# A change to a kernel

A Trainium2 kernel in Tile. Each change is traced through the code before it is run; then its result is given, and at the end why.

## The inputs

From the reference program:

~~~python
D_MODEL = 1024
BATCH = 1
SEQ = 256
DEPTH = 1
D_MIX = D_MODEL
MLSTM_HEADS = 4
MLSTM_DQK = D_MODEL // 16
MLSTM_DV = D_MODEL // 8
GDN_HEADS = 4
GDN_DK = D_MODEL // 8
GDN_DV = D_MODEL // 8
CONV_K = 4
CHUNK = 64
GATE_SOFTCAP = 15.0
ML_QK = MLSTM_HEADS * MLSTM_DQK
ML_V = MLSTM_HEADS * MLSTM_DV
GD_QK = GDN_HEADS * GDN_DK
GD_V = GDN_HEADS * GDN_DV
SPLIT_SIZES = (ML_QK, ML_QK, ML_V, ML_V, MLSTM_HEADS, MLSTM_HEADS,
               GD_QK, GD_QK, GD_V, GD_V, GDN_HEADS, GDN_HEADS)
SPLIT_OFFSETS = tuple(int(o) for o in np.cumsum(SPLIT_SIZES)[:-1])
D_IN_PROJ = int(sum(SPLIT_SIZES))
N_MEM = 256
XA_HEADS = 4
XA_DH = D_MODEL // XA_HEADS
N_EXPERTS = 32
TOP_K = 4
D_EXPERT = D_MODEL
SWIGLU_LIMIT = 7.0
SWIGLU_ALPHA = 1.702
MOE_BLOCK = 256
DEEPNORM_ALPHA = (2.0 * DEPTH) ** 0.25
DEEPNORM_BETA = (8.0 * DEPTH) ** -0.25
LN_EPS = 1e-5
NORM_EPS = 1e-6
kernel_name = 'hybrid_mlstm_gdn_memxattn_moe_deepnorm'
~~~

The reference program's inputs, by name, type and shape:

~~~text
x: float32 [1, 256, 1024]
mem: float32 [1, 256, 1024]
w_in: float32 [1, 1024, 3600]
mlstm_b_i: float32 [1, 4]
mlstm_b_f: float32 [1, 4]
mlstm_norm_w: float32 [1, 512]
gdn_conv_w: float32 [1, 4, 1536]
gdn_a_log: float32 [1, 4]
gdn_dt_bias: float32 [1, 4]
gdn_norm_w: float32 [1, 128]
w_out: float32 [1, 1024, 1024]
ln1_g: float32 [1, 1024]
ln1_b: float32 [1, 1024]
xa_wq: float32 [1, 1024, 1024]
xa_wk: float32 [1, 1024, 1024]
xa_wv: float32 [1, 1024, 1024]
xa_wo: float32 [1, 1024, 1024]
ln2_g: float32 [1, 1024]
ln2_b: float32 [1, 1024]
router_w: float32 [1, 1024, 32]
router_b: float32 [1, 32]
exp_w_gu: float32 [1, 32, 1024, 2048]
exp_b_gu: float32 [1, 32, 2048]
exp_w_down: float32 [1, 32, 1024, 1024]
exp_b_down: float32 [1, 32, 1024]
ln3_g: float32 [1, 1024]
ln3_b: float32 [1, 1024]
~~~

## The kernel

This version passes the check below. Parts that the changes do not touch are left out, as marked.

~~~python
import math
from contextlib import ExitStack
import concourse.bass as bass
import concourse.tile as tile
from concourse import mybir
from concourse.masks import make_identity
from concourse._compat import with_exitstack
F32 = mybir.dt.float32
F32R = mybir.dt.float32r
BF16 = mybir.dt.bfloat16
I32 = mybir.dt.int32
U32 = mybir.dt.uint32
AF = mybir.ActivationFunctionType
ALU = mybir.AluOpType
AX = mybir.AxisListType
P = 128
D = 1024
KT = 8
T = 256
NH = 4
NE = 32
SLOTS = 64
ALPHA = 2.0 ** 0.25
LN_EPS = 1e-5
NORM_EPS = 1e-6
BIG = 1.0e30
OFF = 10000.0
RSQRT_MAGIC = 1597463007.0
C_MLQ, C_MLK, C_MLV, C_MLO = 0, 256, 512, 1024
C_IF, C_GQ, C_GK, C_GV, C_GZ, C_BA = 1536, 1544, 2056, 2568, 3080, 3592
ORDER = "gk0 mv0 gk1 mk0 mq0 gq0 gv0 mo0 mv1 gv1 gz0 gq1 mo1 gz1"
N_WARM3 = 5
RINGS = (6, 3, 6, 5)
WARM = 10
EARLY = 3
SLOTS2 = ("mth", "mtl", "kTh", "kTl", "vmh", "vml")
class Lanes:
    def __init__(self):
        self.now, self.lanes = 0.0, []
    def add(self, gen, delay=0.0):
        self.lanes.append([self.now + delay, gen])
    def run(self, main):
        blocked = None
        while True:
            lane = next((l for l in self.lanes if l[0] <= self.now), None)
            if lane is not None:
                self.step(lane)
            elif blocked is None or blocked():
                blocked = None
                try:
                    got = next(main)
                except StopIteration:
                    return
                if callable(got):
                    blocked = got
                else:
                    self.now += got
            else:
                self.now = min(l[0] for l in self.lanes)
    def step(self, lane):
        try:
            busy, later = next(lane[1])
            self.now += busy
            lane[0] = self.now + later
        except StopIteration:
            self.lanes.remove(lane)
    def drain(self):
        while self.lanes:
            lane = min(self.lanes, key=lambda l: l[0])
            self.now = max(self.now, lane[0])
            self.step(lane)
class Engines:
    def __init__(self, tc):
        self.tc, self.nc, self.ordered = tc, tc.nc, set()
    def __getattr__(self, n):
        e = getattr(self.nc, n)
        return InOrder(self.tc, e) if n in self.ordered else e
class InOrder:
    def __init__(self, tc, eng):
        self.tc, self.eng = tc, eng
    def __getattr__(self, n):
        f = getattr(self.eng, n)
        return lambda *a, **k: self.tc.keep_in_program_order(f(*a, **k))
@with_exitstack
def kernel_body(
    ctx: ExitStack,
    tc: tile.TileContext,
    x, x_t, mem_t, w_in, small, mlstm_norm_w, gdn_norm_w, w_out, ln1_g, ln1_b, xa_wq, xa_wk, xa_wv, xa_wo, ln2_g, ln2_b, ln2_c,
    router_w, router_b, exp_w_gu, exp_b_gu, exp_w_down, exp_b_down, ln3_g, ln3_b,
    out,
    dbg=None,
    n_experts=NE,
    slots=SLOTS,
):
    nc = Engines(tc)
    nc.ordered = {"gpsimd"}
    dbg = dbg or {}
    cst = ctx.enter_context(tc.tile_pool(name="cst", bufs=1, side="left"))
    psp = ctx.enter_context(tc.tile_pool(name="psp", bufs=1, space=bass.MemoryType.PSUM))
    def psum(name):
        return psp.tile([P, 512], F32, tag="tr", name=name, bufs=2)
    def tap(name, ap, sl):
        if name in dbg:
            nc.sync.dma_start(dbg[name][sl], ap)
    ident = cst.tile([P, P], F32, tag="ident", name="ident")
    make_identity(nc, ident)
    rings = [ctx.enter_context(tc.tile_pool(name="ring0", bufs=RINGS[0], side="left"))]
    taken2 = []
    def chunk(name, r=0):
        if r == 2:
            taken2.append(name)
            return at([P, 2048], SLOTS2[(len(taken2) - 1) % 6], name=name)
        return rings[r].tile([P, 2048], F32, tag=f"w{r}", name=name)
    com = ctx.enter_context(tc.tile_pool(name="com", bufs=1, side="left"))
    cw_s = ExitStack()
    cw = cw_s.enter_context(tc.tile_pool(name="cw", bufs=1, side="left"))
    mix_s = ExitStack()
    mix = mix_s.enter_context(tc.tile_pool(name="mix", bufs=1, side="right"))
    def ct(shape, tag, dtype=F32, name=None, bufs=None):
        return com.tile(shape, dtype, tag=tag, name=name or tag, bufs=bufs)
    def wt(shape, tag, dtype=F32, name=None, bufs=None):
        return cw.tile(shape, dtype, tag=tag, name=name or tag, bufs=bufs)
    def ft(shape, tag, dtype=F32, name=None, bufs=None):
        return mix.tile(shape, dtype, tag=tag, name=name or tag, bufs=bufs)
# ... lines 125 to 128 left out
    xs = (ct([P, KT, T], "xth", F32R), ct([P, KT, T], "xtl", F32R))
    xt_in = chunk("xt_in").rearrange("p (k t) -> p k t", k=KT)
    for q in range(4):
        nc.sync.dma_start(xt_in[:, 2 * q:2 * q + 2, :], x_t[q * 256:q * 256 + 256, :].rearrange("(k p) t -> p k t", p=P))
    sml = ft([P, 178], "sml")
    junk0 = ft([P, 1], "junk0")
# ... lines 135 to 146 left out
    class Block:
        def __init__(self, src, c0, name, then=None, rows=None):
            self.src, self.c0, self.name, self.then, self.rows = src, c0, name, then, rows
        def load(self):
            if self.rows is not None:
                self.tv = chunk(self.name).rearrange("p (k c) -> p k c", k=4)
                nc.sync.dma_start(self.tv, self.src[0, self.rows * 512:self.rows * 512 + 512, self.c0:self.c0 + 512]
                                  .rearrange("(k p) c -> p k c", p=P))
                self.parts = [None, None]
                return
            self.tv = chunk(self.name).rearrange("p (k c) -> p k c", k=KT)
            for ks in [slice(k, k + 2) for k in (0, 2, 4, 6)] if self.name == "gk0" else (slice(0, KT),):
                nc.sync.dma_start(self.tv[:, ks, :],
                                  self.src[0, ks.start * P:ks.stop * P, self.c0:self.c0 + 256].rearrange("(k p) c -> p k c", p=P))
            if self.then is not None:
                self.then()
            self.parts = [None, None]
        def split(self, hf):
# ... lines 165 to 167 left out
            hi, lo = both[:, 0], both[:, 1]
            eng = nc.gpsimd if self.name in pool_split and hf == 1 else nc.vector
            for ks in (slice(0, 2), slice(2, 4)) if self.name == "gk0" else (slice(0, 4),):
                src = self.tv[:, hf * 4:hf * 4 + 4][:, ks] if self.rows is None else self.tv[:, :, hf * 256:hf * 256 + 256]
                i = nc.scalar.activation(hi[:, ks], src, AF.Copy)
                j = eng.tensor_sub(lo[:, ks], src, hi[:, ks])
                if self.name == "gk0":
                    pin(i)
# ... lines 176 to 179 left out
    def products(pieces):
# ... lines 181 to 185 left out
        def ahead(i):
            n = blocks.index(pieces[min(i, len(pieces) - 1)]["blk"])
            while loaded[0] < len(blocks) and loaded[0] <= n + RINGS[0] - 2:
                blocks[loaded[0]].load()
                loaded[0] += 1
            while cut[0] < len(pieces) and cut[0] <= i + (2 if i else 1):
                pieces[cut[0]]["blk"].split(pieces[cut[0]]["part"])
                cut[0] += 1
        for n, p in enumerate(pieces):
            blk, hf, fresh = p["blk"], p["hf"], False
            if p["ready"] is not None and not p["ready"]():
                ahead(n - 1)
# ... lines 198 to 204 left out
            for j in p["js"]:
                o = ps[:, j * T:j * T + T]
                js = slice(j * P, j * P + P)
                for k4 in range(4):
                    k = hf * 4 + k4
                    kx = k if blk.rows is None else k4
                    if p["feat"]:
                        a = (wh[:, k4, js], wl[:, k4, js], xh[:, kx, :], xl[:, kx, :])
                    else:
                        a = (xh[:, kx, js], xl[:, kx, js], wh[:, k4, :], wl[:, k4, :])
                    nc.tensor.matmul(o, a[0], a[2], start=fresh, stop=False, skip_group_check=True)
                    fresh = False
                    nc.tensor.matmul(o, a[0], a[3], start=False, stop=False, skip_group_check=True)
                    nc.tensor.matmul(o, a[1], a[2], start=False, stop=(k == KT - 1), skip_group_check=True)
                    if p["fine"]:
                        yield 0.32
# ... lines 221 to 224 left out
    def pp(name):
        return psp.tile([P, 512], F32, tag="pp", name=name, bufs=2)
    def sv(name):
        return psp.tile([P, 512], F32, tag="sv", name=name, bufs=4)
    def transpose_split(src, c, xs, bank=psum, qs=(0, 1), later=0.0):
        for q in qs:
            ps = bank("ps_tr")
            pv = ps.rearrange("p (k t) -> p k t", k=4)
            for i in range(4):
                k = q * 4 + i
                nc.tensor.transpose(pv[:, i, :], src[:, k * P:k * P + P], ident)
            nc.scalar.activation(xs[0][:, q * 4:q * 4 + 4, c * P:c * P + P], pv, AF.Copy)
            nc.vector.tensor_sub(xs[1][:, q * 4:q * 4 + 4, c * P:c * P + P], pv,
                                 xs[0][:, q * 4:q * 4 + 4, c * P:c * P + P])
            yield 0.86, later
    def xs_pair(tag="xt"):
        return (ct([P, KT, T], tag + "h", F32R), ct([P, KT, T], tag + "l", F32R))
    def rsqrt(o, a, t):
        nc.vector.tensor_scalar(t.bitcast(I32), a.bitcast(I32), 1, None, ALU.logical_shift_right)
        nc.vector.tensor_scalar(o.bitcast(I32), t.bitcast(I32), -1.0, RSQRT_MAGIC, ALU.mult, ALU.add)
        for _ in range(3):
            nc.vector.tensor_tensor(t, o, o, ALU.mult)
            nc.vector.scalar_tensor_tensor(t, a, -0.5, t, ALU.mult, ALU.mult)
            nc.vector.scalar_tensor_tensor(o, t, 1.5, o, ALU.add, ALU.mult)
    def rsqrt_from(o, a, s, t):
        nc.vector.reciprocal(o, s)
        nc.vector.tensor_tensor(t, o, o, ALU.mult)
        nc.vector.scalar_tensor_tensor(t, a, -0.5, t, ALU.mult, ALU.mult)
        nc.vector.scalar_tensor_tensor(o, t, 1.5, o, ALU.add, ALU.mult)
    def v4(a):
        return a.rearrange("p (h s) -> p h s", h=NH)
    def bc2(m):
        return m.unsqueeze(1).to_broadcast([P, 2, P])
    def bc4(m):
        return m.unsqueeze(1).to_broadcast([P, NH, P])
    done = set()
    def wait(*flags):
        while not all(f in done for f in flags):
            yield 0.0, 0.4
# ... lines 264 to 290 left out
    RA = ft([64, T], "RA")
    RD = ft([64, T], "RD")
    RB = ft([32, T], "RB")
    RC = ft([64, P], "RC")
# ... lines 295 to 305 left out
    for _ in range(WARM):
# ... lines 307 to 389 left out
    def conv_silu(ps, blk, o):
        y = ft([P, T], "cv_y", bufs=2)
        s = ft([P, T], "cv_s", bufs=2)
        nc.scalar.activation(y, ps, AF.Copy, scale=convw[:, 3, blk:blk + 1])
        for sh in range(1, 4):
            nc.vector.scalar_tensor_tensor(y[:, sh:T], ps[:, 0:T - sh], convw[:, 3 - sh, blk:blk + 1], y[:, sh:T],
                                           ALU.mult, ALU.add)
        nc.scalar.activation(s, y, AF.Tanh)
        nc.vector.scalar_tensor_tensor(o, s, 1.0, y, ALU.add, ALU.mult)
# ... lines 399 to 538 left out
    XY = [(ft([P, 2, 2, P], f"X{c}"), ft([P, 2, 2, P], f"Y{c}")) for c in range(2)]
    def solve_start():
        for c in range(2):
            for t in XY[c]:
                yield 0.0, 2.4
                nc.gpsimd.tensor_copy(t.rearrange("p a r s -> p (a r) s"), bc4(ident))
    def solve(c):
        nn = Nm[c]
        X, Y = XY[c]
        def diag(t, lv, pr=None):
            b = 2 ** lv
            n = P // (2 * b)
            v = t[:, 0, 0, :] if pr is None else t[:, 0, pr, :]
            part = list(v.ap[0])
            return bass.AP(tensor=v.tensor, offset=v.offset,
                           ap=[part, [2 * b, n if pr is not None else 2 * n], [2 * P + b, 2], [1, b]])
        def packed(ps, lv):
            return ps.rearrange("p (m two b) -> p m two b", two=2, b=2 ** lv)
# ... lines 557 to 597 left out
    def um(c, h):
        return XY[c][h % 2][:, 1, h // 2, :]
# ... lines 600 to 604 left out
    pin(nc.scalar.dma_start(mnw, mlstm_norm_w.to_broadcast([P, 512])))
    def head_out(c, po_h, dn, gate, col0, hs, flags):
        k = len(hs)
        ss = ft([P, 4], "ho_s", bufs=2)
# ... lines 609 to 686 left out
    def post_mt(dst, sc, flag):
        def lane(ps):
            nc.scalar.activation(dst.rearrange("p j t -> p (j t)"), ps, AF.Copy, scale=sc)
            yield 0.0, 0.6
            done.add(flag)
        return lane
    def post_mv(j):
        def lane(ps):
            for c in range(2):
                nc.scalar.activation(mv[c][:, 2 * j:2 * j + 2, 0:P],
                                     ps[:, c * T:c * T + T].rearrange("p (h d) -> p h d", h=2), AF.Copy)
            yield 0.0, 0.6
            done.add(f"mv{j}")
        return lane
    def post_mo(j):
        def lane(ps):
            js = slice(j * 256, j * 256 + 256)
            nc.gpsimd.tensor_scalar(mnw[:, js], mnw[:, js], 0.5, None, ALU.mult)
            for c in range(2):
                nc.scalar.activation(og[c][:, js], ps[:, c * T:c * T + T], AF.Tanh, scale=0.5)
                nc.vector.scalar_tensor_tensor(og[c][:, js], og[c][:, js], 1.0, mnw[:, js], ALU.add, ALU.mult)
            yield 0.0, 1.0
            done.add(f"mo{j}")
        return lane
# ... lines 711 to 754 left out
    def mixed_transposed(q, flags):
        for c in range(2):
            yield from wait(*[(f, c) for f in flags])
            if not ms:
                ms.append(rings[0].tile([P, KT, T], F32R, tag="w0", name="msh"))
                ms.append(msl)
            yield from transpose_split(mixed[c], c, ms, qs=(q,))
        yield 0.0, 0.6
        done.add(("mixed", q))
# ... lines 764 to 772 left out
    def piece(blk, hf, xs_, feat, after=(), ready=None, bank=pp, js=(0, 1)):
        jobs.append(dict(blk=blk, hf=hf, part=hf, key=blk, xs=xs_, feat=feat, after=after, ready=ready, bank=bank, js=js,
                         fine=False))
    def job(src, c0, name, xs_, feat, post, ready=None, then=None, bank=pp):
        blk = Block(src, c0, name, then)
        piece(blk, 0, xs_, feat, ready=ready, bank=bank)
        piece(blk, 1, xs_, feat, (post,))
# ... lines 780 to 790 left out
    for i, n in enumerate(ORDER.split()):
        c0, feat, post = of_x[n]
        job(w_in, c0 + int(n[2]) * 256, n, lambda: xs, feat, post,
            then=(lambda: nc.sync.dma_start(x2d, x[0].rearrange("(c p) f -> p c f", p=P))) if i == 7 else None)
    def bcast(src, tag):
        t = ct([P, D], tag)
        pin(nc.scalar.dma_start(t, src.to_broadcast([P, D])))
        return t
    def post_res(j, st, cs=(0, 1)):
        def lane(ps):
            js = slice(j * 256, j * 256 + 256)
            for c in cs:
                nc.vector.scalar_tensor_tensor(x_sb[c][:, js], x_sb[c][:, js], ALPHA, ps[:, c * T:c * T + T], ALU.mult, ALU.add)
                nc.vector.bn_stats(st[:, c, j, :], x_sb[c][:, js])
                done.add(("res", id(st), j, c))
            yield 0.0, 0.7 * len(cs)
        return lane
# ... lines 808 to 837 left out
    rings.append(ctx.enter_context(tc.tile_pool(name="ring1", bufs=RINGS[1], side="right", reuse_waits="tile")))
    rings.append(None)
    att = ctx.enter_context(tc.tile_pool(name="att", bufs=1, side="right", reuse_waits="tile"))
    def at(shape, tag, dtype=F32, name=None, bufs=None):
        return att.tile(shape, dtype, tag=tag, name=name or tag, bufs=bufs)
# ... lines 843 to 848 left out
    slot_of = [1] * RINGS[1] + [0] * EARLY + [2, 2, 2, 2, 0, 2, 2, 0, 0] + [3] * RINGS[3]
    weights, n_loaded, last_load = {}, [0], []
    def gu_src(e, k):
        return exp_w_gu[0, e, k * P:k * P + P, :]
    def prefetch(n):
        while n_loaded[0] < min(n, len(loads)):
            kind, e, i = loads[n_loaded[0]]
            t = chunk(f"{kind}{e}_{i}", slot_of[n_loaded[0] % len(slot_of)])
            n_loaded[0] += 1
            weights[kind, e, i] = t
            if kind == "gu":
                nc.sync.dma_start(t, gu_src(e, i))
            elif e < n_experts - 2:
                nc.sync.dma_start(t.rearrange("p (k f) -> p k f", k=2),
                                  exp_w_down[0, e, i * 256:i * 256 + 256, :].rearrange("(k p) f -> p k f", p=P))
            else:
                tv = t.rearrange("p (o k f) -> p o k f", o=2, k=KT)
                src = exp_w_down[0, e].rearrange("(k p) (o f) -> p o k f", p=P, o=2)[:, :, :, i * P:i * P + P]
                for ks in (slice(0, 4), slice(4, 8)) if (e, i) == (n_experts - 1, 3) else (slice(0, KT),):
                    for o in range(2):
                        last_load[:] = [nc.sync.dma_start(tv[:, o, ks], src[:, o, ks])]
# ... lines 870 to 882 left out
    def x1_transposed():
        for c in range(2):
            yield from wait(("x1", c))
            tap("x1", x_sb[c], slice(c * P, c * P + P))
            if c == 0:
                xs1.extend(xs_pair())
            yield from transpose_split(x_sb[c], c, xs1, later=0.8)
        yield 0.0, 0.6
        done.add("x1t")
    def in_parts(parts, ps):
        nc.scalar.activation(parts[0], ps, AF.Copy)
        nc.vector.tensor_sub(parts[1], ps, parts[0])
    def product_in_parts(o, a, b, start, stop):
        for i, (u, v) in enumerate(((0, 0), (0, 1), (1, 0))):
            nc.tensor.matmul(o, a[u], b[v], start=start and i == 0, stop=stop and i == 2)
    def post_km(j):
        def lane(ps):
            in_parts([a[:, 2 * j:2 * j + 2, :].rearrange("p j t -> p (j t)") for a in kTm], ps)
            yield 0.0, 0.6
            done.add(f"km{j}")
        return lane
    def post_vm(j):
        def lane(ps):
            in_parts([a[:, :, j * 256:j * 256 + 256] for a in vm], ps.rearrange("p (c t) -> p c t", c=2))
            yield 0.0, 0.6
            done.add(f"vm{j}")
        return lane
# ... lines 910 to 971 left out
    def piece_xo(hf, j, c=None):
        js = (0, 1) if c is None else (c,)
        ready = (lambda: all(f"o{h}" in done for h in (2 * hf, 2 * hf + 1)))
        jobs.append(dict(blk=wxo[hf][j // 2], hf=hf, part=j % 2, key=("wxo", j), xs=lambda: oth[hf], feat=False,
                         after=(post_res(j, st2, js),) if hf else (), ready=ready, bank=pp if j < 2 else sv, js=js, fine=True))
# ... lines 977 to 984 left out
        for src, tag in ((ln2_g, "lng"), (ln2_b, "lnb")):
# ... lines 986 to 1003 left out
    rw = at([P, KT, NE], "rw")
# ... lines 1005 to 1009 left out
    iom = at([P, SLOTS], "iom")
    nc.gpsimd.iota(iom, pattern=[[1, SLOTS]], base=int(-OFF), channel_multiplier=0, allow_small_or_imprecise_dtypes=True)
    ioe = at([P, NE], "ioe")
    nc.gpsimd.iota(ioe, pattern=[[1, NE]], base=0, channel_multiplier=0, allow_small_or_imprecise_dtypes=True)
    before = at([P, P], "before")
    ones1 = at([P, 1], "ones1")
    nc.gpsimd.memset(before, 1.0)
    nc.gpsimd.memset(ones1, 1.0)
    nc.gpsimd.affine_select(before, before, pattern=[[1, P]], compare_op=ALU.is_gt, fill=0.0, base=0, channel_multiplier=-1)
    sf = at([P, 2, NE], "sf")
    v8 = at([P, 2, 8], "v8")
    lgs = []
    rank = at([P, 2, NE], "rank")
    def one_hot(name):
        return at([P, 2, T], "pT", name=name, bufs=2)[:, 0].rearrange("p (c j s) -> p c j s", c=2, j=2)
# ... lines 1025 to 1028 left out
    def router_start():
# ... lines 1030 to 1032 left out
        for i in (1, 0):
            g = rw if i == 0 else gb[:, 1].rearrange("p (k e) -> p k e", k=KT)
            nc.gpsimd.tensor_tensor(g, rw, lnc[:, i, :].unsqueeze(2).to_broadcast([P, KT, NE]), ALU.mult)
            nc.vector.tensor_reduce(part[:, i], g.rearrange("p k e -> p e k"), AX.X, ALU.add)
        yield 0.0, 4.0
        ps = sv("ps_lb")
        nc.tensor.matmul(ps[:, 0:2 * NE], ones1.to_broadcast([P, P]), part.rearrange("p i e -> p (i e)"), start=True, stop=True)
        yield 0.2, 0.2
        nc.scalar.activation(sums[:, 0], ps[:, 0:NE], AF.Copy)
        nc.vector.tensor_tensor(sums[:, 1], ps[:, NE:2 * NE], rb, ALU.add)
    def logits(c, j):
        yield from wait(("res", id(st2), j, c))
        if not pl:
            pl.extend([sv("ps_l0"), sv("ps_l1")])
        pt = psum("ps_tr")
        pv = pt[:, 0:2 * P].rearrange("p (i t) -> p i t", i=2)
        for i in range(2):
            nc.tensor.transpose(pv[:, i, :], x_sb[c][:, (2 * j + i) * P:(2 * j + i) * P + P], ident)
        nT = at([P, 2, T], "pr", name="xT", bufs=2)[:, 0].rearrange("p (i t) -> p i t", i=2)
        nc.scalar.activation(nT, pv, AF.Copy)
        yield 0.22, 0.9
        for i in range(2):
            k = 2 * j + i
            nc.tensor.matmul(pl[c][:, 0:NE], nT[:, i, :], rw[:, k, :], start=(n_l[c] == 0), stop=(n_l[c] == KT - 1))
            n_l[c] += 1
        yield 0.43, 0.0
    def norm2(c):
# ... lines 1060 to 1095 left out
        nc.vector.tensor_tensor(eq, ioe.unsqueeze(2).to_broadcast([P, NE, 4]),
                                f8[:, 0:4].unsqueeze(1).to_broadcast([P, NE, 4]), ALU.is_equal)
        nc.vector.tensor_reduce(sf[:, c], eq, AX.X, ALU.add)
        if c == 1:
# ... lines 1100 to 1102 left out
        if c == 1:
            yield from wait(("rank", 0))
        pr_ = sv("ps_r")
        if c == 1:
            nc.tensor.matmul(pr_[:, 0:NE], ones1.to_broadcast([P, P]), sf[:, 0], start=True, stop=False)
        nc.tensor.matmul(pr_[:, 0:NE], before, sf[:, c], start=(c == 0), stop=True)
        yield 0.3, 0.2
        nc.vector.scalar_tensor_tensor(rank[:, c], sf[:, c], -OFF, pr_[:, 0:NE], ALU.mult, ALU.add)
        if not oh0:
            oh0.append(one_hot("oh0"))
        nc.vector.tensor_tensor(oh0[0][:, c], iom.unsqueeze(1).to_broadcast([P, 2, SLOTS]),
                                rank[:, c, 0:2].unsqueeze(2).to_broadcast([P, 2, SLOTS]), ALU.is_equal)
        done.add(("rank", c))
        yield 0.0, 0.5
        while n_l[1] < KT:
            yield 0.0, 0.2
        if not px0:
            px0.extend([psum("ps_x0"), psum("ps_x1")])
        for q in range(2):
            gather_tile(px0[q], c, oh0[0], 4 * q, 4)
            yield 0.86, 0.0
    def keep_warm():
        ps = sv("ps_warm")
        while ("rank", 1) not in done:
            nc.tensor.matmul(ps[:, 0:P], ident, ident, start=True, stop=True)
            yield 0.21, 0.0
    def gather_tile(ps, c, oh, k0, n):
        ohc = oh[:, c].rearrange("p j s -> p (j s)") if len(oh.shape) == 4 else oh[:, c]
        pv = ps.rearrange("p (k s) -> p k s", k=n)
        for k in range(n):
            nc.tensor.matmul(pv[:, k, :], x_sb[c][:, (k0 + k) * P:(k0 + k) * P + P], ohc, start=(c == 0 and k == 0),
                             stop=(c == 1), skip_group_check=True)
    junk = at([P, 1], "junk")
    lanes.add(router_start())
# ... lines 1137 to 1142 left out
    rings.append(ctx.enter_context(tc.tile_pool(name="ring3", bufs=RINGS[3], side="left", reuse_waits="tile")))
    moe = ctx.enter_context(tc.tile_pool(name="moe", bufs=1, side="left"))
    def mt(shape, tag, dtype=F32, name=None, bufs=None):
        return moe.tile(shape, dtype, tag=tag, name=name or tag, bufs=bufs)
    prefetch(len(slot_of))
    nc.ordered = {"gpsimd", "tensor", "scalar"}
    lanes.add(keep_warm())
    lanes.drain()
    nc.ordered = {"gpsimd"}
    biases = ct([P, 2, 512], "lnb", name="biases")
    bgf = biases[:, 0]
    bdn = biases[0:64, 1]
    nc.sync.dma_start(bgf, exp_b_gu[0].rearrange("e (q f) -> (e q) f", f=512))
    for h in range(2):
        nc.sync.dma_start(bdn[h * 32:h * 32 + 32, :], exp_b_down[0, :, h * 512:h * 512 + 512])
    bgh, bgl = (at([P, 512], "pr", F32R, n, bufs=2) for n in ("bgh", "bgl"))
    nc.scalar.activation(bgh, bgf, AF.Copy)
    nc.gpsimd.tensor_sub(bgl, bgf, bgh)
    idal = at([P, P], "before", name="idal")
    nc.gpsimd.tensor_scalar(idal, ident, ALPHA, None, ALU.mult)
    xe_t = []
    def xe_of(b):
        if b == len(xe_t):
            xe_t.append(ct([P, KT, P], ("lng", "lnb")[b], name="xe"))
        return xe_t[b]
    def slots_of(banks, b):
        for q, ps in enumerate(banks):
            nc.scalar.activation(xe_of(b)[:, q * 4:q * 4 + 4, :], ps.rearrange("p (k s) -> p k s", k=4), AF.Copy)
    slots_of(px0, 0)
    G = at([P, 2, 2, NE], "eq", name="G")
    Gh = at([P, 2, NE], "sums", name="Gh")
    def expert_gates():
        ex = lgs[0]
        gs = mt([P, 2, 1], "gs")
        for c in range(2):
            nc.vector.tensor_scalar(ex[:, c], ex[:, c], v8[:, c, 0:1], None, ALU.subtract)
        nc.scalar.activation(ex, ex, AF.Exp)
        nc.vector.tensor_tensor(ex, ex, sf, ALU.mult)
        nc.vector.tensor_reduce(gs, ex, AX.X, ALU.add)
        nc.vector.reciprocal(gs, gs)
        nc.vector.tensor_tensor(G[:, :, 0, :], ex, gs.to_broadcast([P, 2, NE]), ALU.mult)
        nc.vector.tensor_scalar(Gh, G[:, :, 0, :], 0.5, None, ALU.mult)
        nc.vector.tensor_copy(G[:, :, 1, :], G[:, :, 0, :])
    def counts():
        pcn = psum("ps_cn")
        for c in range(2):
            nc.tensor.matmul(pcn[0:1, 0:NE], ones1, sf[:, c], start=(c == 0), stop=(c == 1))
        cnt = mt([1, 1], "cnt")
        cnt_i = mt([1, 1], "cnt_i", I32)
        nc.vector.tensor_reduce(cnt, pcn[0:1, 0:NE], AX.X, ALU.max)
        nc.vector.tensor_copy(cnt_i, cnt)
        return cnt_i
    acc = []
    def gates_transposed():
        pgt = psum("ps_gt")
        for c in range(2):
            nc.tensor.transpose(pgt[0:64, c * P:c * P + P], G[:, c].rearrange("p a e -> p (a e)"), ident)
        GT = at([P, T], "rw", name="GT")
        nc.vector.tensor_copy(GT[0:64], pgt[0:64, 0:T])
        return GT
    def acc_start():
        acc.extend([sv(f"acc{c}{h}") for h in range(2)] for c in range(2))
        for c in range(2):
            for h in range(2):
                pin(nc.tensor.matmul(acc[c][h], GT[h * 32:h * 32 + 32, c * P:c * P + P], bdn[h * 32:h * 32 + 32, :],
                                     start=True, stop=False, skip_group_check=True))
    def acc_residual():
        for c in range(2):
            for h in range(2):
                nc.tensor.matmul(acc[c][h], idal, x_sb[c][:, h * 512:h * 512 + 512], start=False, stop=False,
                                 skip_group_check=True)
    def gather(p, b):
        oh = one_hot("oh")
        for c in range(2):
            for j in range(2):
                nc.vector.tensor_scalar(oh[:, c, j], iom, rank[:, c, 2 * p + j:2 * p + j + 1], None, ALU.is_equal)
        banks = [psum("ps_x0"), psum("ps_x1")]
        for q in range(2):
            for c in range(2):
                gather_tile(banks[q], c, oh, 4 * q, 4)
        slots_of(banks, b)
    def scatter_weights(rk, gh, gp):
        og_ = one_hot("ohg")
        for c in range(2):
            for j in range(2):
                nc.vector.tensor_scalar(og_[:, c, j], iom, rk[c][j], gh[c][j], ALU.is_equal, ALU.mult)
        ps = psum("ps_gp")
        for c in range(2):
            nc.tensor.transpose(ps[:, c * P:c * P + P], og_[:, c].rearrange("p a s -> p (a s)"), ident)
        nc.vector.tensor_copy(gp, ps[:, 0:T])
    def weights_of(es, gp):
        return scatter_weights(*([[a[:, c, e:e + 1] for e in es] for c in range(2)] for a in (rank, Gh)), gp)
    act = []
    def gate_up(sel, xe, w, fills={}, in_order=False):
        pgu = [psp.tile([P, 512], F32, tag="pp", name=n, bufs=2) for n in ("ps_glu", "ps_lin")]
        bs = at([P, 2, T], "pT", F32R, "bs", bufs=2)[:, 0]
        nc.scalar.activation(bs.rearrange("p (q s) -> p q s", q=4), sel.unsqueeze(2).to_broadcast([P, 4, 64]), AF.Copy)
        for k in range(KT):
            for i in range(2):
                for h in range(2):
                    c0 = i * 1024 + h * 512
                    first = nc.tensor.matmul(pgu[i][h * 64:h * 64 + 64, :], xe[:, k, :], w[k][:, c0:c0 + 512],
                                             start=(k == 0), stop=False, skip_group_check=True)
                    if in_order and k == 0:
                        pin(first)
            if k in fills:
                fills[k]()
        for i in range(2):
            for n, bias in enumerate((bgh, bgl)):
                nc.tensor.matmul(pgu[i], bs[:, i * P:i * P + P], bias, start=False, stop=(n == 1), skip_group_check=True)
        if not act:
            ay = ct([P, 2, D], "xtl", name="ay")
            act.extend((ct([P, 4, 512], "xth", name="glu"), ay[:, 0].rearrange("p (j c s) -> p j c s", j=2, c=4),
                        ay[:, 1].rearrange("p (h f) -> p h f", h=2)))
        gl, th, li = (act[0][:, i, :] for i in range(3))
        nc.vector.tensor_scalar(gl, pgu[0], 7.0, None, ALU.min)
        nc.scalar.activation(th, gl, AF.Tanh, scale=0.851)
        nc.vector.tensor_scalar(li, pgu[1], 7.0, -7.0, ALU.min, ALU.max)
        nc.vector.scalar_tensor_tensor(li, li, 1.0, gl, ALU.add, ALU.mult)
        nc.vector.scalar_tensor_tensor(li, th, 1.0, li, ALU.add, ALU.mult)
    def act_transposed(b):
        ps = psum("ps_at")
        pv = ps.rearrange("p (c s) -> p c s", c=4)
        for c in range(4):
            nc.tensor.transpose(pv[:, c, :], act[0][:, 2, c * P:c * P + P], ident)
        nc.scalar.activation(act[1][:, b], pv, AF.Copy)
    def scatter_pair(gps):
        for c in range(2):
            for h in range(2):
                nc.tensor.matmul(acc[c][h], gps[h][:, c * P:c * P + P], act[2][:, h, :], start=False, stop=False,
                                 skip_group_check=True)
    def rows_of(b, h):
        return slice((h ^ b) * 64, (h ^ b) * 64 + 64)
    def down_rows(b, w, y=None):
        py = psum("ps_y")
        for kt in range(KT):
            f, c = kt // 4, kt % 4
            for h in range(2):
                nc.tensor.matmul(py[rows_of(b, h), :], act[1][:, b, c, f * 64:f * 64 + 64],
                                 w[kt // 2][:, (kt % 2) * 1024 + h * 512:(kt % 2) * 1024 + h * 512 + 512],
                                 start=(kt == 0), stop=(kt == KT - 1), skip_group_check=True)
        if y is None:
            nc.vector.tensor_copy(act[2][rows_of(b, 0), 0, :], py[rows_of(b, 0), :])
            nc.scalar.activation(act[2][rows_of(b, 1), 1, :], py[rows_of(b, 1), :], AF.Copy)
        else:
            nc.vector.tensor_copy(y, py)
    def w_of(kind, e, n):
        return [weights[kind, e, i] for i in range(n)]
    def gate_up_of(e, **kw):
        gate_up(ident[:, 4 * e:4 * e + 4], xe_t[e // 2 % 2][:, :, e % 2 * 64:e % 2 * 64 + 64], w_of("gu", e, KT), **kw)
    def rows_of_norm3(i):
        for h in range(2):
            ps = psum("ps_gb3")
            nc.tensor.matmul(ps, ident[0:4, 2 * i + h:2 * i + h + 1].to_broadcast([4, P]), act[0][0:4, 3], start=True, stop=True)
            nc.scalar.activation(gb3[:, i, h * 512:h * 512 + 512], ps, AF.Copy)
    last = n_experts - 1
    n_pairs = n_experts // 2
    def weights_half(p, i):
        if i == 0:
            gp = at([P, 2, T], "qT", name="gp")
            gps[:] = [gp[:, j] for j in range(2)]
        weights_of(((2 * p, 2 * p + 1), (2 * p + 1, 2 * p))[i], gps[i])
    gps = []
    nc.ordered = {"gpsimd", "tensor"}
    for p in range(n_pairs):
        a, b = 2 * p, 2 * p + 1
        final = p == n_pairs - 1
        prefetch(24 * (p + 2) - 2)
        if p == 1:
            for i, src in enumerate((ln3_g, ln3_b)):
                nc.sync.dma_start(act[0][2 * i:2 * i + 2, 3, :], src[0].rearrange("(h f) -> h f", h=2))
        if final:
            nc.ordered = {"gpsimd", "tensor", "vector", "scalar"}
        gate_up_of(a, in_order=p == 0)
        if p == 0:
            expert_gates()
            cnt_i = counts()
            GT = gates_transposed()
            acc_start()
            acc_residual()
            act_transposed(0)
        else:
            down_rows(1, w_of("dn", a - 1, 4))
            act_transposed(0)
            scatter_pair(gps)
        if not final:
            gate_up_of(b)
            gather(p + 1, (p + 1) % 2)
            weights_half(p, 0)
            down_rows(0, w_of("dn", a, 4))
            weights_half(p, 1)
            act_transposed(1)
        else:
            gb3 = rings[0].tile([P, 2, D], F32, tag="w0", name="gb3")
            fills = {}
            for i in range(2):
                fills[2 + i] = lambda i=i: weights_half(p, i)
                fills[4 + i] = lambda i=i: rows_of_norm3(i)
            gate_up_of(b, fills=fills)
    def down_columns(b, i):
        cs = slice(i * P, i * P + P)
        w = weights["dn", last - 1 + b, i].rearrange("p (o k f) -> p o k f", o=2, k=KT)
        rows = [rows_of(b, h) for h in range(2)]
        py = [psum("ps_y"), pp("ps_y")]
        for kt in range(KT):
            f, c = kt // 4, kt % 4
            for h in range(2):
                nc.tensor.matmul(py[h][rows[h], 0:P], act[1][:, b, c, f * 64:f * 64 + 64], w[:, h, kt, :],
                                 start=(kt == 0), stop=(kt == KT - 1), skip_group_check=True)
        nc.vector.tensor_copy(act[2][rows[0], 0, cs], py[0][rows[0], 0:P])
        nc.scalar.activation(act[2][rows[1], 1, cs], py[1][rows[1], 0:P], AF.Copy)
    def scatter_columns(i):
        cs = slice(i * P, i * P + P)
        for h in range(2):
            for c in range(2):
                nc.tensor.matmul(acc[c][h][:, cs], gps[h][:, c * P:c * P + P], act[2][:, h, cs], start=False, stop=(i == 3),
                                 skip_group_check=True)
    def stats_columns(i):
        for h in range(2):
            for c in range(2):
                nc.vector.bn_stats(st3[:, c, i * 2 + h, :], acc[c][h][:, i * P:i * P + P])
    down_columns(0, 0)
    ps = psum("ps_warm")
    for _ in range(N_WARM3):
        nc.tensor.matmul(ps[:, 0:P], ident, ident, start=True, stop=True)
    act_transposed(1)
    down_columns(1, 0)
    down_columns(0, 1)
    scatter_columns(0)
    nc.ordered = {"gpsimd"}
    taken = [slot_of[(n_loaded[0] - 1 - i) % len(slot_of)] for i in range(5)] + [0]
    spare = [r for r in range(4) for _ in range(RINGS[r] - taken.count(r))]
    def w_chunk(src, name, r):
        t = chunk(name, r)
        nc.sync.dma_start(t if len(src.shape) == 2 else t.rearrange("p (k f) -> p k f", k=2), src)
        return t
    with tc.issue_after(last_load[0].ins):
        cnt_v = nc.values_load(cnt_i, min_val=0, max_val=T)
    with tc.If(cnt_v > SLOTS):
        with tc.For_i(0, n_experts) as e:
            wg2 = [w_chunk(exp_w_gu[0, bass.ds(e, 1), k * P:k * P + P, :].rearrange("o p f -> (o p) f"), f"ov_gu{k}", spare[k])
                   for k in range(KT)]
            wd2 = [w_chunk(exp_w_down[0, bass.ds(e, 1), i * 256:i * 256 + 256, :].rearrange("o (k p) f -> p (o k) f", p=P),
                           f"ov_dn{i}", spare[KT + i]) for i in range(4)]
            rk0 = mt([P, 2], "ov_rk0")
            gh0 = mt([P, 2], "ov_gh0")
            bs0 = mt([P, 4], "ov_bs0")
            for c in range(2):
                nc.vector.tensor_copy(rk0[:, c:c + 1], rank[:, c, bass.ds(e, 1)])
                nc.vector.tensor_copy(gh0[:, c:c + 1], Gh[:, c, bass.ds(e, 1)])
            nc.vector.tensor_copy(bs0, ident[:, bass.ds(e * 4, 4)])
            for rnd in range(1, T // SLOTS):
                rk_ = mt([P, 2], "ov_rk")
                nc.vector.tensor_scalar(rk_, rk0, -float(rnd * SLOTS), None, ALU.add)
                ohr = at([P, 2, SLOTS], "before", name="ov_oh")
                ps = psum("ps_x")
                for c in range(2):
                    nc.vector.tensor_scalar(ohr[:, c], iom, rk_[:, c:c + 1], None, ALU.is_equal)
                    gather_tile(ps, c, ohr, 0, KT)
                xe2 = xe_t[n_pairs % 2][:, :, 0:64]
                nc.scalar.activation(xe2, ps.rearrange("p (k s) -> p k s", k=KT), AF.Copy)
                gp2 = at([P, T], "rw", name="ov_gp")
                scatter_weights(*([[a[:, c:c + 1]] * 2 for c in range(2)] for a in (rk_, gh0)), gp2)
                gate_up(bs0, xe2, wg2)
                act_transposed(0)
                y2 = act[0][:, 0, :]
                down_rows(0, wd2, y2)
                for c in range(2):
                    for h in range(2):
                        nc.tensor.matmul(acc[c][h], gp2[h * 64:h * 64 + 64, c * P:c * P + P], y2[h * 64:h * 64 + 64, :],
                                         start=False, stop=False, skip_group_check=True)
    st3 = act[0][:, 0, 0:96].rearrange("p (c n s) -> p c n s", c=2, n=8)
    mv3 = mt([P, 2, 2], "mv3")
    va3, rs3, rt3, nm3, nr3, sd3 = (mt([P, 2, 1], n) for n in ("va3", "rs3", "rt3", "nm3", "nr3", "sd3"))
    nc.ordered = {"gpsimd", "tensor", "vector", "scalar"}
    nc.scalar.activation(junk, eps, AF.Sqrt)
    stats_columns(0)
    for i in range(1, 4):
        if i > 1:
            down_columns(0, i)
            scatter_columns(i - 1)
            stats_columns(i - 1)
        down_columns(1, i)
    scatter_columns(3)
    stats_columns(3)
    for c in range(2):
        nc.vector.bn_aggr(mv3[:, c, :], st3[:, c].rearrange("p a b -> p (a b)"))
    nc.vector.tensor_scalar(nm3, mv3[:, :, 0:1], -1.0, None, ALU.mult)
    nc.vector.tensor_scalar(va3, mv3[:, :, 1:2], LN_EPS, None, ALU.add)
    o3 = ct([P, 2, D], "xth", name="o3")
    hs = [slice(h * 512, h * 512 + 512) for h in range(2)]
    def store(c, h):
        (nc.sync, nc.scalar)[h].dma_start(out[0, c * P:c * P + P, hs[h]], o3[:, c, hs[h]])
    nc.scalar.activation(sd3, mv3[:, :, 1:2], AF.Sqrt, bias=eps)
    for h in range(2):
        nc.scalar.activation(o3[:, 0, hs[h]], acc[0][h], AF.Identity, bias=nm3[:, 0])
        nc.gpsimd.tensor_tensor(o3[:, 0, hs[h]], o3[:, 0, hs[h]], gb3[:, 0, hs[h]], ALU.mult)
    nc.vector.scalar_tensor_tensor(o3[:, 1, hs[0]], acc[1][0], mv3[:, 1, 0:1], gb3[:, 0, hs[0]], ALU.subtract, ALU.mult)
    rsqrt_from(rs3, va3, sd3, rt3)
    nc.vector.tensor_tensor(nr3, nm3, rs3, ALU.mult)
    nc.scalar.activation(o3[:, 1, hs[1]], acc[1][1], AF.Identity, bias=nr3[:, 1], scale=rs3[:, 1])
    nc.vector.scalar_tensor_tensor(o3[:, 1, hs[0]], o3[:, 1, hs[0]], rs3[:, 1], gb3[:, 1, hs[0]], ALU.mult, ALU.add)
    store(1, 0)
# ... lines 1446 to 1452 left out
_INS = ['x', 'x_t', 'mem_t', 'w_in', 'small', 'mlstm_norm_w', 'gdn_norm_w', 'w_out', 'ln1_g', 'ln1_b', 'xa_wq',
        'xa_wk', 'xa_wv', 'xa_wo', 'ln2_g', 'ln2_b', 'ln2_c', 'router_w', 'router_b', 'exp_w_gu', 'exp_b_gu', 'exp_w_down',
        'exp_b_down', 'ln3_g', 'ln3_b']
_OUTS = [((1, 256, 1024), 'float32')]
def _layouts(inputs):
    import numpy as _np
    a = {n: _np.asarray(v) for n, v in inputs.items()}
    w = a["w_in"][0]
# ... lines 1461 to 1471 left out
def kernel(**inputs):
    import numpy as _np
    import concourse.bacc as _bacc
    import concourse.tile as _tile
    from concourse import mybir as _mybir
    from concourse.bass_utils import run_bass_kernel_spmd as _run
    nc = _bacc.Bacc("TRN2", target_bir_lowering=False, num_devices=1)
    arrays, args = {}, []
    for name, a in _layouts(inputs).items():
        arrays[f"in_{name}_dram"] = a
        args.append(nc.dram_tensor(f"in_{name}_dram", a.shape, _mybir.dt.from_np(a.dtype), kind="ExternalInput").ap())
    for i, (shape, dtype) in enumerate(_OUTS):
        dt = _mybir.dt.from_np(_np.dtype(dtype))
        args.append(nc.dram_tensor(f"out_{i}_dram", shape, dt, kind="ExternalOutput").ap())
    with _tile.TileContext(nc) as tc:
        kernel_body(tc, *args)
    r = _run(nc, [arrays], core_ids=[0])
    got = tuple(r.results[0][f"out_{i}_dram"] for i in range(len(_OUTS)))
    return got[0]
~~~

## The check

Each version is built for the chip and then run in the instruction-level simulator with its race detector on. The run must end, and the outputs must be finite and agree with the reference within bounds. A version can fail by a data race, a semaphore race, a deadlock, NaN or inf, wrong values, a read of memory that it has not written, or a refusal by the build. The simulator fills memory that was never written with NaN and refuses most reads of bytes that still belong to an earlier tile. Tile gives a tile its slot at its first write; tiles of one tag take their slots in the order in which the code first writes them, while other ready work may be reordered; a deadlock over slots is found when the kernel is built.

## Change 1, to the kernel above

~~~diff
--- before.py
+++ after.py
@@ -33,6 +33,7 @@
 RINGS = (6, 3, 6, 5)
 WARM = 10
 EARLY = 3
+OVERFLOW_AT = 11
 SLOTS2 = ("mth", "mtl", "kTh", "kTl", "vmh", "vml")
 class Lanes:
     def __init__(self):
@@ -1238,10 +1239,11 @@
         bs = at([P, 2, T], "pT", F32R, "bs", bufs=2)[:, 0]
         nc.scalar.activation(bs.rearrange("p (q s) -> p q s", q=4), sel.unsqueeze(2).to_broadcast([P, 4, 64]), AF.Copy)
         for k in range(KT):
+            wk = w(k)
             for i in range(2):
                 for h in range(2):
                     c0 = i * 1024 + h * 512
-                    first = nc.tensor.matmul(pgu[i][h * 64:h * 64 + 64, :], xe[:, k, :], w[k][:, c0:c0 + 512],
+                    first = nc.tensor.matmul(pgu[i][h * 64:h * 64 + 64, :], xe[:, k, :], wk[:, c0:c0 + 512],
                                              start=(k == 0), stop=False, skip_group_check=True)
                     if in_order and k == 0:
                         pin(first)
@@ -1277,19 +1279,20 @@
         py = psum("ps_y")
         for kt in range(KT):
             f, c = kt // 4, kt % 4
+            wk = w(kt // 2) if kt % 2 == 0 else wk
             for h in range(2):
                 nc.tensor.matmul(py[rows_of(b, h), :], act[1][:, b, c, f * 64:f * 64 + 64],
-                                 w[kt // 2][:, (kt % 2) * 1024 + h * 512:(kt % 2) * 1024 + h * 512 + 512],
+                                 wk[:, (kt % 2) * 1024 + h * 512:(kt % 2) * 1024 + h * 512 + 512],
                                  start=(kt == 0), stop=(kt == KT - 1), skip_group_check=True)
         if y is None:
             nc.vector.tensor_copy(act[2][rows_of(b, 0), 0, :], py[rows_of(b, 0), :])
             nc.scalar.activation(act[2][rows_of(b, 1), 1, :], py[rows_of(b, 1), :], AF.Copy)
         else:
             nc.vector.tensor_copy(y, py)
-    def w_of(kind, e, n):
-        return [weights[kind, e, i] for i in range(n)]
+    def w_of(kind, e):
+        return lambda i: weights[kind, e, i]
     def gate_up_of(e, **kw):
-        gate_up(ident[:, 4 * e:4 * e + 4], xe_t[e // 2 % 2][:, :, e % 2 * 64:e % 2 * 64 + 64], w_of("gu", e, KT), **kw)
+        gate_up(ident[:, 4 * e:4 * e + 4], xe_t[e // 2 % 2][:, :, e % 2 * 64:e % 2 * 64 + 64], w_of("gu", e), **kw)
     def rows_of_norm3(i):
         for h in range(2):
             ps = psum("ps_gb3")
@@ -1297,6 +1300,45 @@
             nc.scalar.activation(gb3[:, i, h * 512:h * 512 + 512], ps, AF.Copy)
     last = n_experts - 1
     n_pairs = n_experts // 2
+    def overflow(p):
+        spare = [slot_of[(n_loaded[0] + i) % len(slot_of)] for i in range(2)]
+        def w_chunk(src, name, i):
+            t = chunk(name, spare[i % 2])
+            nc.gpsimd.dma_start(t if len(src.shape) == 2 else t.rearrange("p (k f) -> p k f", k=2), src)
+            return t
+        cnt_v = nc.values_load(cnt_i, min_val=0, max_val=T)
+        with tc.If(cnt_v > SLOTS):
+            with tc.For_i(0, n_experts) as e:
+                rk0 = mt([P, 2], "ov_rk0")
+                gh0 = mt([P, 2], "ov_gh0")
+                bs0 = mt([P, 4], "ov_bs0")
+                for c in range(2):
+                    nc.vector.tensor_copy(rk0[:, c:c + 1], rank[:, c, bass.ds(e, 1)])
+                    nc.vector.tensor_copy(gh0[:, c:c + 1], Gh[:, c, bass.ds(e, 1)])
+                nc.vector.tensor_copy(bs0, ident[:, bass.ds(e * 4, 4)])
+                for rnd in range(1, T // SLOTS):
+                    rk_ = mt([P, 2], "ov_rk")
+                    nc.vector.tensor_scalar(rk_, rk0, -float(rnd * SLOTS), None, ALU.add)
+                    ohr = at([P, 2, SLOTS], "before", name="ov_oh")
+                    ps = psum("ps_x")
+                    for c in range(2):
+                        nc.vector.tensor_scalar(ohr[:, c], iom, rk_[:, c:c + 1], None, ALU.is_equal)
+                        gather_tile(ps, c, ohr, 0, KT)
+                    xe2 = xe_t[p % 2][:, :, 0:64]
+                    nc.scalar.activation(xe2, ps.rearrange("p (k s) -> p k s", k=KT), AF.Copy)
+                    gp2 = at([P, T], "rw", name="ov_gp")
+                    scatter_weights(*([[a[:, c:c + 1]] * 2 for c in range(2)] for a in (rk_, gh0)), gp2)
+                    gate_up(bs0, xe2, lambda k: w_chunk(
+                        exp_w_gu[0, bass.ds(e, 1), k * P:k * P + P, :].rearrange("o p f -> (o p) f"), f"ov_gu{k}", k))
+                    act_transposed(0)
+                    y2 = act[0][:, 0, :]
+                    down_rows(0, lambda i: w_chunk(
+                        exp_w_down[0, bass.ds(e, 1), i * 256:i * 256 + 256, :].rearrange("o (k p) f -> p (o k) f", p=P),
+                        f"ov_dn{i}", i), y2)
+                    for c in range(2):
+                        for h in range(2):
+                            nc.tensor.matmul(acc[c][h], gp2[h * 64:h * 64 + 64, c * P:c * P + P], y2[h * 64:h * 64 + 64, :],
+                                             start=False, stop=False, skip_group_check=True)
     def weights_half(p, i):
         if i == 0:
             gp = at([P, 2, T], "qT", name="gp")
@@ -1307,7 +1349,7 @@
     for p in range(n_pairs):
         a, b = 2 * p, 2 * p + 1
         final = p == n_pairs - 1
-        prefetch(24 * (p + 2) - 2)
+        prefetch(24 * (p + 2) - 2 if p != OVERFLOW_AT else 24 * p + 36)
         if p == 1:
             for i, src in enumerate((ln3_g, ln3_b)):
                 nc.sync.dma_start(act[0][2 * i:2 * i + 2, 3, :], src[0].rearrange("(h f) -> h f", h=2))
@@ -1318,20 +1360,24 @@
             expert_gates()
             cnt_i = counts()
             GT = gates_transposed()
+            gate_up_of(b, fills={1: lambda: act_transposed(0)})
             acc_start()
-            acc_residual()
-            act_transposed(0)
         else:
-            down_rows(1, w_of("dn", a - 1, 4))
+            down_rows(1, w_of("dn", a - 1))
             act_transposed(0)
             scatter_pair(gps)
         if not final:
-            gate_up_of(b)
+            if p:
+                gate_up_of(b)
             gather(p + 1, (p + 1) % 2)
             weights_half(p, 0)
-            down_rows(0, w_of("dn", a, 4))
+            down_rows(0, w_of("dn", a))
             weights_half(p, 1)
             act_transposed(1)
+            if p == 0:
+                acc_residual()
+            if p == OVERFLOW_AT:
+                overflow(p)
         else:
             gb3 = rings[0].tile([P, 2, D], F32, tag="w0", name="gb3")
             fills = {}
@@ -1369,48 +1415,6 @@
     down_columns(1, 0)
     down_columns(0, 1)
     scatter_columns(0)
-    nc.ordered = {"gpsimd"}
-    taken = [slot_of[(n_loaded[0] - 1 - i) % len(slot_of)] for i in range(5)] + [0]
-    spare = [r for r in range(4) for _ in range(RINGS[r] - taken.count(r))]
-    def w_chunk(src, name, r):
-        t = chunk(name, r)
-        nc.sync.dma_start(t if len(src.shape) == 2 else t.rearrange("p (k f) -> p k f", k=2), src)
-        return t
-    with tc.issue_after(last_load[0].ins):
-        cnt_v = nc.values_load(cnt_i, min_val=0, max_val=T)
-    with tc.If(cnt_v > SLOTS):
-        with tc.For_i(0, n_experts) as e:
-            wg2 = [w_chunk(exp_w_gu[0, bass.ds(e, 1), k * P:k * P + P, :].rearrange("o p f -> (o p) f"), f"ov_gu{k}", spare[k])
-                   for k in range(KT)]
-            wd2 = [w_chunk(exp_w_down[0, bass.ds(e, 1), i * 256:i * 256 + 256, :].rearrange("o (k p) f -> p (o k) f", p=P),
-                           f"ov_dn{i}", spare[KT + i]) for i in range(4)]
-            rk0 = mt([P, 2], "ov_rk0")
-            gh0 = mt([P, 2], "ov_gh0")
-            bs0 = mt([P, 4], "ov_bs0")
-            for c in range(2):
-                nc.vector.tensor_copy(rk0[:, c:c + 1], rank[:, c, bass.ds(e, 1)])
-                nc.vector.tensor_copy(gh0[:, c:c + 1], Gh[:, c, bass.ds(e, 1)])
-            nc.vector.tensor_copy(bs0, ident[:, bass.ds(e * 4, 4)])
-            for rnd in range(1, T // SLOTS):
-                rk_ = mt([P, 2], "ov_rk")
-                nc.vector.tensor_scalar(rk_, rk0, -float(rnd * SLOTS), None, ALU.add)
-                ohr = at([P, 2, SLOTS], "before", name="ov_oh")
-                ps = psum("ps_x")
-                for c in range(2):
-                    nc.vector.tensor_scalar(ohr[:, c], iom, rk_[:, c:c + 1], None, ALU.is_equal)
-                    gather_tile(ps, c, ohr, 0, KT)
-                xe2 = xe_t[n_pairs % 2][:, :, 0:64]
-                nc.scalar.activation(xe2, ps.rearrange("p (k s) -> p k s", k=KT), AF.Copy)
-                gp2 = at([P, T], "rw", name="ov_gp")
-                scatter_weights(*([[a[:, c:c + 1]] * 2 for c in range(2)] for a in (rk_, gh0)), gp2)
-                gate_up(bs0, xe2, wg2)
-                act_transposed(0)
-                y2 = act[0][:, 0, :]
-                down_rows(0, wd2, y2)
-                for c in range(2):
-                    for h in range(2):
-                        nc.tensor.matmul(acc[c][h], gp2[h * 64:h * 64 + 64, c * P:c * P + P], y2[h * 64:h * 64 + 64, :],
-                                         start=False, stop=False, skip_group_check=True)
     st3 = act[0][:, 0, 0:96].rearrange("p (c n s) -> p c n s", c=2, n=8)
     mv3 = mt([P, 2, 2], "mv3")
     va3, rs3, rt3, nm3, nr3, sd3 = (mt([P, 2, 1], n) for n in ("va3", "rs3", "rt3", "nm3", "nr3", "sd3"))
~~~

### Trace

1. Hunks in the diff's order.
- `OVERFLOW_AT = 11`: a constant.
- `gate_up`: weights come from a call, `wk = w(k)`; PSUM tag "pp", SBUF tag "pT".
- `down_rows`: `wk = w(kt // 2) if kt % 2 == 0 else wk`; tag "tr".
- `w_of` returns a lambda, and `gate_up_of` follows it.
- `overflow(p)`: the late If/For block becomes a function. Chunks are created at use, from two spare entries, by `nc.gpsimd.dma_start`.
- `prefetch`: at p=11 the limit is 24*11+36 = 300 instead of 310.
- p=0: gate_up of b moves before `acc_start`, with `act_transposed(0)` in its fills; `acc_residual` moves to the end of the pair.
- Calls: `gate_up_of(b)` only `if p`; `overflow(p)` at p=11.
- The old block goes, along with its `nc.ordered = {"gpsimd"}`.

2. New callables. For kt=0,1 `w(0)` is called once; for kt=2,3 `w(1)`; for kt=6,7 `w(3)`. Even kt always comes first, so `wk` is bound. The old column offset `(kt % 2) * 1024 + h * 512` is kept. In gate_up, k=0..7 gives one call each, shared by four matmuls. The normal path returns `weights[kind, e, i]`, the same tile as the list held. Each call in overflow makes one new tile, so 8+4 = 12 chunks a round.

3. Does p=0 lose expert a's activations? Trace order: gate_up(a) writes `li`, which is `act[0][:, 2]`. gate_up(b) then runs k=0, k=1 and `fills[1]`, whose transposes read `act[0][:, 2]`; only after k=7 are `gl` and `li` written for b. Tile records the reads before the writes, so `act[1][:, 0]` receives a's values. b's "pp" banks need a's two vector reads finished; these do not depend on b. `ps_at` takes a "tr" slot after `ps_cn` and `ps_gt`, which are evacuated by vector work already traced. The in-order tensor stream holds no cycle here.

4. The p=0 accumulators and shared tags. `biases` has tag "lnb" with one buffer, and `xe_of(1)` has the same tag. The last read of `bdn` is in `acc_start`; `gather(1, 1)`, which first writes xe_t[1], is traced after it. `idal` (tag "before") is read by the moved `acc_residual`; the next tile on "before" is `ohr`, at p=11. `GT` (tag "rw") is read in `acc_start`; `gp2` follows at p=11. `acc_start` uses `start=True` over each whole bank, and `acc_residual` uses `start=False` later in program order, with tensor in `nc.ordered`. The first `scatter_pair` comes at p=1. The Trainium skill's PSUM page says a matmul without first_mm adds where the bit is set; each `acc_start` matmul covers all 512 columns, so the sum survives the move.

5. Ring occupancy at p=11. `slot_of` has 3 + 3 + 9 + 5 = 20 entries. The order in `loads` is in left-out lines. Counting is still possible: consumption through p=11 covers gate/up of experts 0..23 and down of experts 0..22, that is 24*8 + 23*4 = 284 chunks. If `loads` follows the order of use, or groups each pair with the last down weights at its end, the live loads at overflow are 284..299: 16 chunks, positions 4..19. Free are positions 0..3. `spare` is `slot_of[300 % 20]` and `slot_of[301 % 20]`, both ring 1, whose three positions 0, 1, 2 last held loads 280..282, already consumed.

6. Could a load traced before the If need a slot freed only after it? The last, 299, reuses position 19 from load 279, consumed in pair 11. The reduced limit 300 is what secures this: under the old limit, 304 would need the slot of 284, a down chunk of expert 23 read at p=12. With 300 every pending load can be placed before the block.

7. Ring 1 in the loop. Round 1: gu0, gu1, gu2 take three slots; gu3 waits for the four matmuls of gu0, and so on; dn0 waits for gu5. Each round takes 12, an iteration 36. The DMA for chunk k depends only on matmuls of chunk k-3, earlier in the tensor order. `gpsimd` is in order, but the only gpsimd instructions in the block are these DMAs. No cycle. After the loop, load 300 takes ring 1 in trace order.

8. Is a DMA from gpsimd legal? Source and tile are both float32; the shapes are 128 × 2048, or 128 × 2 × 1024. The Trainium skill's DMA page describes plain DMAs on the software path, with descriptors made by GpSimd; its starvation behind two-port VectorE work delays without blocking for ever. No transpose is involved. Rows are contiguous for at least 4 KiB, so the descriptor count is small. The dynamic source `bass.ds(e, 1)` is the old expression.

9. Does overflow clobber state that pair 12 needs?
- `xe2` is xe_t[11 % 2] = xe_t[1], pair 11's tokens, already read by both gate_ups; `gather(12, 0)` filled xe_t[0].
- `act_transposed(0)` writes `act[1][:, 0]`, read already by `down_rows(0)`; b's `act[1][:, 1]` stays for `down_rows(1)` at p=12.
- `act[2]` with a's rows is untouched because `y2` is passed; `y2` is `act[0][:, 0]`, dead by then.
- `gps` is on "qT"; overflow writes `gp2` on "rw".
- The LayerNorm rows sit in `act[0][0:4, 3]`; overflow writes indices 0..2 only.
Every pending value keeps its bytes.

10. PSUM in overflow. "sv" is full with acc; `ps_x`, `ps_gp`, `ps_at`, `ps_y` rotate over two "tr" banks, and gate_up uses the two "pp" banks. Nothing from pair 11 is unread: `py` went to act[2], and `ps_at` to act[1][:, 1]. The acc matmuls use `start=False, stop=False`, as the later scatters of pairs 11..15 require.

11. The condition value. `cnt_i` is written at p=0, in its own tag. `values_load` lost its `issue_after`; that edge ordered it behind the last weight load, while the data dependency on `cnt_i` is Tile's own. Tensor work inside the block is now also kept in program order; trace order there is a valid dataflow order.

12. The tail without the block. From p=15 all four engines stay ordered; `scatter_columns(0)` is followed directly by `stats_columns(0)`. It writes `st3` over `act[0][:, 0]`, last read by gate_up of expert 31: `th` on ScalarE and `li` on VectorE. Tile tracks both. acc columns 0..127 receive their last matmul in `scatter_columns(0)` before `bn_stats`, a tracked read. `gb3` and the last loads keep their ring 0 order, since overflow takes no ring 0 slot.

13. No fault follows from the printed lines. The riskiest new access is the overflow chunks' writing into ring 1 while weights are still live; `24 * p + 36` with `slot_of[(n_loaded[0] + i) % len(slot_of)]` closes it. What remains uncertain is the hidden `loads` order and the builder's handling of ordered tensor and gpsimd work inside the loop. The forecast is that the version passes.

Verdict before the run: it passes the check (chance of passing: 77 in 100).

### Result

The version deadlocked.

~~~text
DeadlockException: Deadlock detected!
Tile ov_gu0_6540 (needed by I-6482, BassTileConditionalBlock from kernel.py::1310) is waiting for a slot of tag 'w1' of pool 'ring1' (bufs=3); only 1 of that tag's slots is held (by gu24_0_6056), but this control-flow block can't start until as many are free as its body uses.
Tile dn24_1_6899 (needed by I-6900, InstDMACopy from kernel.py::863) is waiting for a slot of tag 'w0' of pool 'ring0' (bufs=6); all of that tag's slots are held by dn23_0_6260, dn23_3_6266, gu24_1_6058, gu24_2_6060, gu24_3_6062, gu25_0_6268.
Tile gu26_0_6905 (needed by I-6906, InstDMACopy from kernel.py::861) is waiting for a slot of tag 'mth' of pool 'att' (bufs=1); all of that tag's slots are held by gu24_4_6252.
Tile gu26_1_6907 (needed by I-6908, InstDMACopy from kernel.py::861) is waiting for a slot of tag 'mtl' of pool 'att' (bufs=1); all of that tag's slots are held by gu24_5_6254.
Tile gu26_2_6909 (needed by I-6910, InstDMACopy from kernel.py::861) is waiting for a slot of tag 'kTh' of pool 'att' (bufs=1); all of that tag's slots are held by gu24_6_6256.
Tile gu26_3_6911 (needed by I-6912, InstDMACopy from kernel.py::861) is waiting for a slot of tag 'kTl' of pool 'att' (bufs=1); all of that tag's slots are held by gu24_7_6258.
Tile gu26_5_6915 (needed by I-6916, InstDMACopy from kernel.py::861) is waiting for a slot of tag 'vmh' of pool 'att' (bufs=1); all of that tag's slots are held by dn23_1_6262.
Tile gu26_6_6917 (needed by I-6918, InstDMACopy from kernel.py::861) is waiting for a slot of tag 'vml' of pool 'att' (bufs=1); all of that tag's slots are held by dn23_2_6264.
Tile dn25_1_6923 (needed by I-6924, InstDMACopy from kernel.py::863) is waiting for a slot of tag 'w3' of pool 'ring3' (bufs=5); all of that tag's slots are held by gu25_1_6270, gu25_2_6272, gu25_3_6274, gu25_4_6276, gu25_5_6278.
If the tiles on a line above must be live at the same time, raise bufs= for their tag or give some of them another tag.
[cut]
~~~

## Trying a fix

The message says the block at `overflow` needs tag `w1` (bufs=3) with as many slots free as its body uses; `gu24_0` holds one. Both `spare` entries, `slot_of[0]` and `slot_of[1]`, are ring 1, whose three slots the body's chunks rotate through. The listed holders, `gu24_0` to `gu25_5`, are 8+4+6 = 18 chunks, so the cap 300 in `prefetch` leaves indices 282 to 299 live, not step 5's 16; the two-chunk offset likely comes from the left-out `loads`. Index 282, position 2, is read only at p=12, traced after the block. A repair must leave one whole ring free. Capping at 282 would free ring 1 but hold nothing ahead; capping at 295 frees ring 3, positions 15 to 19, and keeps 13 chunks. The printed list is cut.

~~~diff
--- before.py
+++ after.py
@@ -1350,5 +1350,5 @@
         a, b = 2 * p, 2 * p + 1
         final = p == n_pairs - 1
-        prefetch(24 * (p + 2) - 2 if p != OVERFLOW_AT else 24 * p + 36)
+        prefetch(24 * (p + 2) - 2 if p != OVERFLOW_AT else 24 * p + 31)
         if p == 1:
             for i, src in enumerate((ln3_g, ln3_b)):
~~~

With 295 loads, `spare` becomes `slot_of[15]` and `slot_of[16]`, both ring 3. Its five slots last held indices 275 to 279, consumed in pair 11, and the next loads for them are traced after the block. Load 294 reuses the slot of 274, also consumed, so no earlier load waits on the block. The remaining risk is a hidden second fault: ordered tensor and gpsimd work inside the loop, or another tag beyond the cut. A pass is likely. Chance of passing: 73 in 100.

The patched version passed the check.

The pass confirms that with ring 3 wholly free the block can start; the patched version was not run on a chip. The patch cures the circular wait. It gives up prefetching five chunks, `gu25_1` to `gu25_5`, ahead of the block. "A repair must leave one whole ring free" is too strong: a body that takes no more slots than are free would also start. "Capping at 282 would free ring 1" is false: at p=10 `prefetch` is already called with `24 * (p + 2) - 2` = 286, so load 282, `gu24_0`, is traced by then, and a lower limit at p=11 takes no load back. The two-chunk offset follows from the listed holders, but that it comes from the left-out `loads` is a guess; no run tested the other hunks alone.

## Why change 1 failed

The message itself gives the rule for tiles created in the body: a control-flow block starts only when as many slots of their tag are free as its body uses for them, so slots that come free during the body do not count. Before the change, `spare` subtracted `taken.count(r)` from each ring, and the body created one chunk for each entry that it used. It therefore asked no ring for more slots than `taken` left free.

On a chip. The build stops while the instructions are being ordered, so no program exists and nothing reaches a chip.

The trace in hindsight. Step 7 went wrong: "Round 1: gu0, gu1, gu2 take three slots; gu3 waits" treated the body as taking slots one at a time and never asked what the `If` block needs free before it starts.

Step 5 supplied the false premise "Free are positions 0..3", with ring 1 "already consumed". Step 6's naming of load 284 as "a down chunk of expert 23" is false too: by the message's holders it is `gu24_2`, though it is still read at p=12.

A printed clue stood in `range(2)`: two entries were reserved while `RINGS[1]` is 3, so the third position should have been treated as possibly live. Step 13 then named the ring 1 chunks as the riskiest access and took the lines that reserve only two entries as closing it. The patched version passed with only the cap lowered.

To carry over. When tiles are created inside a Tile control-flow block, such as an `If`, count the slots of each tag that the body uses and check that as many can be free before the block starts, without waiting for a holder whose release is traced after it.
